# A change to a kernel

A Trainium2 kernel in Tile. Each change is traced through the code before it is run; then its result is given, and at the end why.

## The inputs

From the reference program:

~~~python
D_MODEL = 2048
BATCH = 1
SEQ = 256
DEPTH = 1
ATT_WIDTH = D_MODEL // 2
ATT_HEAD_DIM = 64
ATT_HEADS = ATT_WIDTH // ATT_HEAD_DIM
ATT_KV_HEADS = 4
ATT_KV_WIDTH = ATT_KV_HEADS * ATT_HEAD_DIM
WINDOW = 128
ATT_BLOCK = 128
ML_WIDTH = D_MODEL // 2
ML_HEADS = 4
ML_HEAD_DIM = ML_WIDTH // ML_HEADS
ML_CHUNK = 64
CONV_WIDTH = 4
F_BIAS_LO = 3.0
F_BIAS_HI = 6.0
N_BRANCHES = 2
PEER_HEADS = 8
N_KEYS = 128
N_EXPERTS = N_KEYS * N_KEYS
PEER_KEY_DIM = 128
PEER_TOPK_HALF = 16
PEER_TOPK = 16
PEER_TOKEN_BLOCK = 128
EPS = 1e-6
NEG_INF = -1e30
IN_SIZES = (ATT_WIDTH, ATT_KV_WIDTH, ATT_KV_WIDTH,
            ML_WIDTH, ML_WIDTH, ML_WIDTH, ML_WIDTH, ML_HEADS, ML_HEADS,
            N_BRANCHES * D_MODEL)
IN_WIDTH = sum(IN_SIZES)
F_OFFSET = ATT_WIDTH + 2 * ATT_KV_WIDTH + 4 * ML_WIDTH + ML_HEADS
kernel_name = "hybrid_swa_mlstm_peer_block"
_drawn_inputs = setup_inputs
def setup_inputs(seed: int = 0) -> dict:
    key = jax.random.key(seed)
    ks = jax.random.split(key, 20)
    f32 = jnp.float32
    def nrm(k, shape, scale):
        return jax.random.normal(k, shape, f32) * scale
    Dp = DEPTH
    b_in = nrm(ks[3], (Dp, IN_WIDTH), 0.02)
    b_in = b_in.at[:, F_OFFSET:F_OFFSET + ML_HEADS].add(jnp.linspace(F_BIAS_LO, F_BIAS_HI, ML_HEADS))
    return {
        "x": nrm(ks[0], (BATCH, SEQ, D_MODEL), 1.0),
        "norm_mix_g": 1.0 + nrm(ks[1], (Dp, D_MODEL), 0.02),
        "w_in": nrm(ks[2], (Dp, D_MODEL, IN_WIDTH), D_MODEL ** -0.5),
        "b_in": b_in,
        "conv_w": nrm(ks[4], (Dp, CONV_WIDTH, 2 * ML_WIDTH), CONV_WIDTH ** -0.5),
        "conv_b": nrm(ks[5], (Dp, 2 * ML_WIDTH), 0.02),
        "q_norm_g": 1.0 + nrm(ks[6], (Dp, ATT_HEAD_DIM), 0.02),
        "k_norm_g": 1.0 + nrm(ks[7], (Dp, ATT_HEAD_DIM), 0.02),
        "sinks": nrm(ks[8], (Dp, ATT_HEADS), 0.5),
        "ml_norm_g": 1.0 + nrm(ks[9], (Dp, ML_WIDTH), 0.02),
        "w_proj_att": nrm(ks[10], (Dp, ATT_WIDTH, D_MODEL), ATT_WIDTH ** -0.5),
        "w_proj_ml": nrm(ks[11], (Dp, ML_WIDTH, D_MODEL), ML_WIDTH ** -0.5),
        "w_out": nrm(ks[12], (Dp, D_MODEL, D_MODEL), D_MODEL ** -0.5),
        "norm_ffn_g": 1.0 + nrm(ks[13], (Dp, D_MODEL), 0.02),
        "w_peer_q": nrm(ks[14], (Dp, D_MODEL, PEER_HEADS * 2 * PEER_KEY_DIM), D_MODEL ** -0.5),
        "peer_keys": nrm(ks[15], (Dp, PEER_HEADS, 2, N_KEYS, PEER_KEY_DIM), PEER_KEY_DIM ** -0.5),
        "peer_u": nrm(ks[16], (Dp, N_EXPERTS, D_MODEL), D_MODEL ** -0.5),
        "peer_v": nrm(ks[17], (Dp, N_EXPERTS, D_MODEL), PEER_HEADS ** -0.5),
    }
def setup_inputs(seed=0):
    import zlib
    import numpy as np
    out = dict(_drawn_inputs(seed))
    spreads = {}
    factors = {'norm_mix_g': 2.693,
     'conv_b': 36.402,
     'q_norm_g': 6.733,
     'k_norm_g': 6.597,
     'sinks': 143.628,
     'ml_norm_g': 15.082,
     'norm_ffn_g': 13.741}
    for name, (base, spread) in spreads.items():
        noise = np.random.default_rng([zlib.crc32(name.encode()), seed]).standard_normal(out[name].shape)
        drawn = base * np.exp(spread * noise) if base else spread * noise
        out[name] = __import__('jax').numpy.asarray(drawn.astype(out[name].dtype))
    for name, factor in factors.items():
        out[name] = (out[name] * factor).astype(out[name].dtype)
    return out
~~~

## The kernel

This version passes the check below. Parts that the changes do not touch are left out, as marked.

~~~python
from contextlib import ExitStack
import concourse.bass as bass
import concourse.tile as tile
from concourse import mybir
from concourse._compat import with_exitstack
from concourse.masks import make_identity
F32 = mybir.dt.float32
F32R = mybir.dt.float32r
U32 = mybir.dt.uint32
I32 = mybir.dt.int32
AF = mybir.ActivationFunctionType
OP = mybir.AluOpType
AX = mybir.AxisListType
PSUM = bass.MemoryType.PSUM
DRAM = bass.MemoryType.DRAM
P = 128
T = 256
NT = T // P
D = 2048
KT = D // P
AH, AKV, DH = 16, 4, 64
MH, MD = 4, 256
PH, NK, TOPK = 8, 128, 16
NE = NK
EPS = 1e-6
NEG = -1e30
LOW = -3.0e38
HU = 1024
QU = 512
SP = 32
ND = T - SP
PARTS = P // SP
HD = D // PARTS
ROW = 0.75
@with_exitstack
def hybrid_block_kernel(ctx: ExitStack, tc: tile.TileContext, a, out):
    nc = tc.nc
    V, S, G, PE = nc.vector, nc.scalar, nc.gpsimd, nc.tensor
    cst = ctx.enter_context(tc.tile_pool(name="cst", bufs=1))
    strm = ctx.enter_context(tc.tile_pool(name="strm", bufs=4))
    xx = ctx.enter_context(tc.tile_pool(name="xx", bufs=1))
    dram = ctx.enter_context(tc.tile_pool(name="dram", bufs=1, space=DRAM))
    pmm = ctx.enter_context(tc.tile_pool(name="pmm", bufs=4, space=PSUM))
    psd = ctx.enter_context(tc.tile_pool(name="psd", bufs=4, space=PSUM))
    def pool(stack, name, bufs=1):
        return stack.enter_context(tc.tile_pool(name=name, bufs=bufs, reuse_waits="tile"))
    S.preload_act_table_set("natural_log_exp_and_others")
    ident = cst.tile([P, P], F32, name="ident")
    make_identity(nc, ident)
    ones = cst.tile([P, P], F32, name="ones")
    V.memset(ones, 1.0)
    rb = cst.tile([P, T], F32, name="rb")
    rcol = cst.tile([P, NT], F32, name="rcol")
    gcol = cst.tile([P, 2 * KT], F32, name="gcol")
    nc.sync.dma_start(gcol, a["gcol"])
    def rows(src, n):
        return bass.AP(tensor=src.tensor, offset=src.offset, ap=[[0, P], [1, n]])
    def rsqrt_(dst, src, tmp, n):
        V.tensor_scalar(src, src, 1.0 / n, EPS, op0=OP.mult, op1=OP.add)
        S.activation(dst, src, AF.Ln)
        S.activation(dst, dst, AF.Exp, scale=-0.5)
        V.tensor_mul(tmp, dst, dst)
        V.tensor_mul(tmp, tmp, src)
        V.tensor_scalar(tmp, tmp, -0.5, 1.5, op0=OP.mult, op1=OP.add)
        V.tensor_mul(dst, dst, tmp)
    def sigm(dst, src, nbias=0.0):
        S.activation(dst, src, AF.Exp, scale=-1.0, bias=nbias)
        V.tensor_scalar(dst, dst, 1.0, 1e38, op0=OP.add, op1=OP.min)
        sh = list(dst.shape)
        r = wk.tile(sh, F32, name=f"sr{sh[1]}", bufs=2)
        S.activation(r, dst, AF.Ln)
        S.activation(r, r, AF.Exp, scale=-1.0)
        V.tensor_mul(dst, dst, r)
        V.scalar_tensor_tensor(dst, dst, 2.0, r, op0=OP.subtract, op1=OP.mult, reverse0=True)
    def split(hi, lo, src):
        S.activation(hi, src, AF.Copy)
        V.tensor_sub(lo, src, hi.bitcast(F32))
    def load(src):
        raw = strm.tile([P, HU], F32, name="raw")
        nc.sync.dma_start(raw, src)
        return raw
    def parts_of(raw):
        hi = strm.tile([P, HU], F32R, name="hi", bufs=2)
        lo = strm.tile([P, HU], F32R, name="lo", bufs=2)
        split(hi, lo, raw)
        return hi, lo
    side, later, rows_todo = [], [], []
    pace = [0.0, 0.0]
    row_rate = [0.0]
    def cost(x):
        return x[0] if isinstance(x, tuple) else 1.0
    def tick():
        x = side.pop(0)
        f = x[1] if isinstance(x, tuple) else x
        if callable(f):
            f()
        elif next(f, f) is None:
            side.insert(min(1, len(side)), x)
    def flush():
        while later:
            later.pop(0)()
    def drain():
        flush()
        while side:
            tick()
    def step(parts, consume, rate):
# ... lines 107 to 111 left out
        pace[0] = min(pace[0] + rate, 4.0)
# ... lines 113 to 118 left out
        while side and pace[0] >= cost(side[0]):
            pace[0] -= cost(side[0])
            tick()
    def run(units, rate=1.0):
        ready = None
        for u in units:
            nxt = (parts_of(load(u[0])), u[1])
            if ready:
                step(*ready, rate)
            ready = nxt
        if ready:
            step(*ready, rate)
    def ws_units(src, X, evac, kts=KT):
        st = {}
        per = HU // P
        def consume(h):
            def f(parts):
                if h == 0:
                    st["ps"] = pmm.tile([P, QU], F32, name="mm")
                ps = st["ps"]
                hi, lo = parts
                for j in range(per):
                    k = h * per + j
                    w = slice(j * P, (j + 1) * P)
                    PE.matmul(ps, hi[:, w], X[:, k].rearrange("p s t -> p (s t)"), start=(k == 0), stop=False)
                for j in range(per):
                    k = h * per + j
                    w = slice(j * P, (j + 1) * P)
                    PE.matmul(ps[:, :T], lo[:, w], X[:, k, 0], start=False, stop=(k == kts - 1))
                if h == kts // per - 1:
                    evac(ps)
            return f
        return [(src[:, h * HU:(h + 1) * HU], consume(h)) for h in range(kts // per)]
    def wm_units(src, X, evac, pre):
# ... lines 153 to 155 left out
        def consume(h):
            def f(parts):
                if h == 0:
                    st["ps"] = [pmm.tile([P, QU], F32, name="mm") for _ in range(NT)]
                    pre()
                hi, lo = [[part[:, q * QU:(q + 1) * QU] for q in range(per)] for part in parts]
                todo = [(q, t) for q in range(per) for t in range(NT)]
                for q, t in todo:
                    k = h * per + q
                    ts = slice(t * P, (t + 1) * P)
                    PE.matmul(st["ps"][t], xh[:, k, ts], hi[q], start=(k == 0), stop=False)
                    PE.matmul(st["ps"][t], xl[:, k, ts], hi[q], start=False, stop=False)
                for q, t in todo:
                    k = h * per + q
                    ts = slice(t * P, (t + 1) * P)
                    PE.matmul(st["ps"][t], xh[:, k, ts], lo[q], start=False, stop=(k == KT - 1))
                if h == KT // per - 1:
                    for t in range(NT):
                        evac(t, st["ps"][t])
            return f
        return [(src[:, h * HU:(h + 1) * HU], consume(h)) for h in range(KT // per)]
    def total(dst, a_, b_):
        S.activation(dst, b_, AF.Copy)
        V.tensor_add(dst, a_, dst)
    def finish_norm(acc):
        ps = psd.tile([P, QU], F32, name="sd")
        PE.matmul(ps[:, :T], ones, acc, start=True, stop=True)
        nv = wk.tile([P, T], F32, name="nv", tag="b1", bufs=NB["b1"])
        nsc = wk.tile([P, T], F32, name="nsc", tag="b1", bufs=NB["b1"])
        S.activation(nv, ps[:, :T], AF.Copy)
        rsqrt_(rb, nv, nsc, D)
        pc = psd.tile([P, QU], F32, name="sd")
        for t in range(NT):
            PE.transpose(pc[:, t * P:(t + 1) * P], rb[:, t * P:(t + 1) * P], ident)
        V.tensor_copy(rcol, pc[:, 0:T:P])
    x1d = dram.tile([T, D], F32, name="x1d")
    xgd = dram.tile([P, KT, ND], F32, name="xgd")
    exd = dram.tile([SP, PH * TOPK], F32, name="exd")
    X = xx.tile([P, KT, 2, T], F32R, name="X")
    mixer = ExitStack()
    mg = pool(mixer, "mg", 1)
    acol = mg.tile([P, 2 * KT * 6 + 2 * KT], F32, name="acol")
# ... lines 198 to 203 left out
    at = mg.tile([P, KT // 2, 2, T], F32R, name="at")
    mlx = mg.tile([P, KT // 2, 2, T], F32R, name="mlx")
    sqa = mg.tile([P, T], F32, name="sqa")
    wk = pool(mixer, "wk", 2)
    NB = {"b4": 4, "b2": 3, "b1": 6}
    mixs = ExitStack()
    mix = pool(mixs, "mix", 1)
    nbg = mg.tile([P, 2 * KT], F32, name="nbg")
    def load_x(c):
        xt = wk.tile([P, 4, T], F32, name="xt", tag="b4", bufs=NB["b4"])
        nc.sync.dma_start(xt, a["xT"][:, c * 4:(c + 1) * 4])
        return xt
    def norm_x(c):
        xt = xts[c]
        for j in range(4):
            k = c * 4 + j
            sq = wk.tile([P, T], F32, name="sq", tag="b1", bufs=NB["b1"])
# ... lines 221 to 228 left out
            xg = wk.tile([P, T], F32, name="xg", tag="b1", bufs=NB["b1"])
            V.tensor_scalar(xg, xt[:, j], gcol[:, k:k + 1], None, op0=OP.mult)
            split(X[:, k, 0], X[:, k, 1], xg)
    bgt = mix.tile([2 * MH, 1], F32, name="bgt")
    diff = mix.tile([P, P], F32, name="diff")
    tri = mix.tile([P, P], F32, name="tri")
    mskT = mix.tile([P, P], F32, name="mskT")
    msk = mix.tile([P, 2, P], F32, name="msk")
    sel = mix.tile([MH, MH, P], F32, name="sel")
    snk = mix.tile([P, AH], F32, name="snk")
    def mixer_consts():
        nc.sync.dma_start(bgt, a["bgt"])
        G.iota(diff, pattern=[[1, P]], base=0, channel_multiplier=-1, allow_small_or_imprecise_dtypes=True)
        V.tensor_scalar(tri, diff, 0.0, None, op0=OP.is_ge)
        V.tensor_scalar(mskT, diff, 0.0, NEG, op0=OP.is_lt, op1=OP.mult)
        V.tensor_scalar(msk[:, 0], diff, 0.0, NEG, op0=OP.is_le, op1=OP.mult)
        V.tensor_scalar(msk[:, 1], diff, 0.0, NEG, op0=OP.is_gt, op1=OP.mult)
        V.tensor_copy(sel, ident[:MH, :MH].unsqueeze(2).to_broadcast([MH, MH, P]))
        nc.sync.dma_start(snk, rows(a["sinks"], AH))
    gt = mix.tile([P, NT, 2 * MH], F32, name="gt")
    cc = mix.tile([P, 3, MH], F32, name="cc")
    em = mix.tile([P, NT, MH], F32, name="em")
    mr = [mix.tile([MH, 3, P], F32, name=f"mr{i}") for i in range(2)]
    mrow = mr[1]
    def evac_if(ps):
        rows_ = mix.tile([2 * MH, T], F32, name="ifr")
# ... lines 255 to 257 left out
        S.activation(rows_, rows_, AF.Identity, bias=bgt)
        def turn_gates():
            gps = psd.tile([P, QU], F32, name="sd")
            for t in range(NT):
                PE.transpose(gps[:, t * 8:t * 8 + 8], rows_[:, t * P:(t + 1) * P], ident[:2 * MH, :2 * MH])
            V.tensor_copy(gt, gps[:, 0:16].rearrange("p (t g) -> p t g", g=8))
            side.append(gate_chain())
        later.append(turn_gates)
    def gate_chain():
        fg = gt[:, :, 4:8]
        ig = gt[:, :, 0:4]
        lf = mix.tile([P, NT, MH], F32, name="lf")
        lft = mix.tile([P, NT, MH], F32, name="lft")
        V.tensor_scalar(lft, fg, -1.0, None, op0=OP.mult)
        V.tensor_max(lft, lft, fg)
        S.activation(lft, lft, AF.Exp, scale=-1.0)
        S.activation(lft, lft, AF.Ln, bias=1.0)
        V.tensor_scalar(lf, fg, 0.0, None, op0=OP.min)
        V.tensor_sub(lf, lf, lft)
        yield
        bps = psd.tile([P, QU], F32, name="sd")
# ... lines 279 to 281 left out
        bt = mix.tile([P, NT, MH], F32, name="bt")
# ... lines 283 to 286 left out
        cps = psd.tile([P, QU], F32, name="sd")
# ... lines 288 to 291 left out
        r0 = mix.tile([MH, 1], F32, name="r0")
# ... lines 293 to 304 left out
        mps = psd.tile([P, QU], F32, name="sd")
# ... lines 306 to 309 left out
        S.activation(em, em, AF.Exp, scale=-1.0)
    zqk = mix.tile([P, KT, T + 3], F32, name="zqk")
    G.memset(zqk[:, :, 0:3], 0.0)
    mqk = zqk[:, :, 3:]
    def conv(n):
        z = zqk[:, n]
        ac = wk.tile([P, T], F32, name="ac", tag="b1", bufs=NB["b1"])
        S.activation(ac, z[:, 0:T], AF.Identity, bias=cb[:, n:n + 1], scale=cw[:, n, 0:1])
        for j in range(1, 4):
            V.scalar_tensor_tensor(ac, z[:, j:j + T], cw[:, n, j:j + 1], ac, op0=OP.mult, op1=OP.add)
        e = wk.tile([P, T], F32, name="e", tag="b1", bufs=NB["b1"])
        sigm(e, ac)
        V.tensor_mul(mqk[:, n], ac, e)
    def evac_conv(n):
        def f(ps):
            total(mqk[:, n], ps[:, :T], ps[:, T:])
            V.tensor_mul(mqk[:, n], mqk[:, n], rb)
            later.append(lambda: S.activation(mqk[:, n], mqk[:, n], AF.Identity, bias=bz[:, n:n + 1]))
            side.append(lambda: conv(n))
        return f
# ... lines 330 to 344 left out
    p2 = parts_of(raws[2])
# ... lines 346 to 352 left out
    units = []
# ... lines 354 to 358 left out
    aqk = mix.tile([P, NT, 1280], F32, name="aqk", tag="aqk")
    av = mix.tile([P, NT, 256], F32, name="av")
    v1 = mix.tile([P, NT, MH, MD + 1], F32, name="v1")
    V.memset(v1[:, :, :, MD:MD + 1], 1.0)
    bt_cur = {}
    def pre_bias(b):
        def f():
            t = wk.tile([P, QU], F32, name="bb")
            nc.sync.dma_start(t, rows(a["bm"][b:b + 1], QU))
            bt_cur[b] = t
        return f
# ... lines 370 to 372 left out
            def stt(dst, sl):
                V.scalar_tensor_tensor(dst, ps[:, sl] if len(dst.shape) == 2 else
                                       ps[:, sl].rearrange("p (h d) -> p h d", d=MD),
                                       rcol[:, t:t + 1],
                                       bb[:, sl] if len(dst.shape) == 2 else
                                       bb[:, sl].rearrange("p (h d) -> p h d", d=MD),
                                       op0=OP.mult, op1=OP.add)
# ... lines 380 to 389 left out
    units = []
# ... lines 391 to 393 left out
    NQ = AH + AKV
    ss = mix.tile([P, NT, NQ], F32, name="ss")
    sst = mix.tile([P, NT, NQ], F32, name="sst")
    rq = mix.tile([P, NT, NQ], F32, name="rq")
    for t in range(NT):
        for g in range(5):
            sqt = wk.tile([P, 4, DH], F32, name="sq", tag="b1", bufs=NB["b1"])
# ... lines 401 to 404 left out
    qkT = mg.tile([P, AH // 2 + AKV, T], F32, name="qkT", tag="gA")
    qT = qkT[:, 0:AH // 2]
    kT = qkT[:, AH // 2:]
    for t in range(NT):
        ts = slice(t * P, (t + 1) * P)
        for g in range(4):
            src = aqk[:, t, g * 256:(g + 1) * 256].rearrange("p (h d) -> p h d", d=DH)
            V.tensor_mul(src, src, rq[:, t, g * 4:(g + 1) * 4].unsqueeze(2).to_broadcast([P, 4, DH]))
            ps = psd.tile([P, QU], F32, name="sd")
# ... lines 414 to 417 left out
        kd = wk.tile([P, AKV, 2, DH], F32, name="kd", tag="b2", bufs=NB["b2"])
# ... lines 419 to 421 left out
        ps = psd.tile([P, QU], F32, name="sd")
# ... lines 423 to 425 left out
    def attend(t, g):
# ... lines 427 to 429 left out
        s2 = wk.tile([P, 4, T], F32, name="s2", tag="b4", bufs=NB["b4"])
        for hp in range(2):
            ps = psd.tile([P, QU], F32, name="sd")
# ... lines 433 to 444 left out
        mx = wk.tile([P, 3, 4], F32, name="mx")
# ... lines 446 to 457 left out
        po = psd.tile([P, QU], F32, name="sd")
        blocks = range(k0 // P, NT)
        for kb in blocks:
            pt = psd.tile([P, QU], F32, name="sd")
# ... lines 462 to 464 left out
            pT = wk.tile([P, 4, P], F32, name="pT", tag="b2", bufs=NB["b2"])
# ... lines 466 to 476 left out
    mo = mix.tile([P, NT, MH * MD], F32, name="mo", tag="aqk")
    units = []
# ... lines 479 to 482 left out
    mlg = mix.tile([P, MH * MD], F32, name="mlg")
# ... lines 484 to 489 left out
    def mlstm_head(h):
        pm = psd.tile([P, QU], F32, name="sd")
        PE.matmul(pm[:, 0:T], sel[:, h], mrow[:, 0:NT].rearrange("h t q -> h (t q)"), start=True, stop=True)
        yield
        dT = wk.tile([P, 3, P], F32, name="dT")
# ... lines 495 to 499 left out
        ps = psd.tile([P, QU], F32, name="sd")
# ... lines 501 to 508 left out
        sc = MD ** -0.5
# ... lines 510 to 512 left out
        hv = wk.tile([P, NT, MD], F32, name="hv", tag="b2", bufs=NB["b2"])
        sm = wk.tile([P, 4, NT], F32, name="sm")
        yield
        for t in range(NT):
            pn = psd.tile([P, QU], F32, name="sd")
# ... lines 518 to 531 left out
            sq = wk.tile([P, T], F32, name="sq", tag="b1", bufs=NB["b1"])
# ... lines 533 to 538 left out
        pt = psd.tile([P, QU], F32, name="sd")
# ... lines 540 to 546 left out
    gA = mg.tile([P, KT, T], F32, name="gA", tag="gA")
    def sig(dst, ps, n):
        total(dst, ps[:, :T], ps[:, T:])
        V.tensor_mul(dst, dst, rb)
        later.append(lambda: sigm(dst, dst, nbg[:, n:n + 1]))
    def evac_gA(n):
        return lambda ps: sig(gA[:, n], ps, n)
    gm = {}
    def evac_gM(n):
        def f(ps):
            gm[n] = wk.tile([P, T], F32, name="gm", tag="b1", bufs=NB["b1"])
            sig(gm[n], ps, KT + n)
        return f
    def evac_pA(n):
        def f(ps):
            s = wk.tile([P, T], F32, name="pa", tag="b1", bufs=NB["b1"])
            total(s, ps[:, :T], ps[:, T:])
            V.tensor_mul(gA[:, n], s, gA[:, n])
        return f
    def evac_pM(n):
        def f(ps):
            s = wk.tile([P, T], F32, name="pm", tag="b1", bufs=NB["b1"])
            total(s, ps[:, :T], ps[:, T:])
            V.tensor_mul(gm[n], s, gm[n])
            V.tensor_add(gm[n], gm[n], gA[:, n])
            split(mx_[:, n, 0], mx_[:, n, 1], gm[n])
        return f
    units = []
    for n in range(KT):
        units += ws_units(a["w_g"][n], X, evac_gA(n))
    for n in range(KT):
        units += ws_units(a["w_pa"][n], at, evac_pA(n), kts=KT // 2)
    run(units, 1.0)
    drain()
    mixs.close()
    late = pool(mixer, "late", 1)
    mx_ = late.tile([P, KT, 2, T], F32R, name="mx_")
    units = []
    for n in range(KT + 1):
# ... lines 586 to 590 left out
        units += ws_units(a["w_pm"][n], mlx, evac_pM(n), kts=KT // 2)
    run(units)
    X2 = xx.tile([P, KT, 2, T], F32R, name="X")
    stage = {}
    def turn_x1(n, x1, so):
        pt = psd.tile([P, QU], F32, name="sd")
        for t in range(NT):
            PE.transpose(pt[:, t * P:(t + 1) * P], x1[:, t * P:(t + 1) * P], ident)
        V.tensor_copy(so[:, :, (n % 4) * P:(n % 4 + 1) * P],
                      pt[:, 0:T].rearrange("p (t d) -> p t d", d=P))
        if n % 4 == 3:
            c0 = (n - 3) * P
            nc.sync.dma_start(x1d[:, c0:c0 + QU].rearrange("(t p) d -> p t d", p=P), so)
    def evac_out(n):
        def f(ps):
            if n % 4 == 0:
                stage["x"] = wk.tile([P, 4, T], F32, name="xt", tag="b4", bufs=NB["b4"])
                nc.sync.dma_start(stage["x"], a["xT"][:, n:n + 4])
                stage["o"] = wk.tile([P, NT, QU], F32, name="xo", tag="b4", bufs=NB["b4"])
# ... lines 610 to 612 left out
            sq = wk.tile([P, T], F32, name="sq", tag="b1", bufs=NB["b1"])
            S.activation(sq, x1, AF.Square)
            if n == 0:
                G.tensor_copy(sqa, sq)
            else:
                G.tensor_add(sqa, sqa, sq)
            xg = wk.tile([P, T], F32, name="xg", tag="b1", bufs=NB["b1"])
            V.tensor_scalar(xg, x1, gcol[:, KT + n:KT + n + 1], None, op0=OP.mult)
            split(X2[:, n, 0], X2[:, n, 1], xg)
            S.dma_start(xgd[:, n], xg[:, SP:])
            later.append(lambda so=stage["o"]: turn_x1(n, x1, so))
        return f
    units = []
    for n in range(KT):
        units += ws_units(a["w_o"][n], mx_, evac_out(n))
    run(units)
    flush()
    finish_norm(sqa)
    mixer.close()
    exc = pool(ctx, "exc", 1)
    NS = PH * TOPK
    iot = ones
    G.iota(iot, pattern=[[1, P]], base=0, channel_multiplier=0, allow_small_or_imprecise_dtypes=True)
    gT = exc.tile([P, T], F32, name="gT")
    ngT = exc.tile([P, T], F32, name="ngT")
    i0T = exc.tile([P, T], F32, name="i0T")
    i1T = exc.tile([P, T], F32, name="i1T")
    part = exc.tile([P, 1], F32, name="part")
    for c in range(PARTS):
        V.memset(part[c * SP:(c + 1) * SP], float(c))
    pair = exc.tile([P, SP], F32, name="pair")
    V.tensor_reduce(pair, ident.rearrange("p (c t) -> p t c", c=PARTS), axis=AX.X, op=OP.add)
    NSL = 6
    slab = [exc.tile([P, HD], F32, name=f"slab{j}") for j in range(NSL)]
    NA = 80
    wA = exc.tile([P, NA, ND], F32, name="wA")
    eb = pool(ctx, "eb", 2)
    def load_xg():
        nc.sync.dma_start(wA[:, 0:KT], xgd)
    def norm_xg(c):
        xs = wA[:, 4 * c:4 * c + 4]
        V.tensor_mul(xs, xs, rb[:, SP:].unsqueeze(1).to_broadcast([P, 4, ND]))
    side += [(0.1, load_xg)] + [(1.0, lambda c=c: norm_xg(c)) for c in range(KT // 4)]
    second = []
    tks = ExitStack()
    tk = pool(tks, "tk", 1)
    keysT = tk.tile([P, 2 * PH, NK], F32, name="keysT", tag="keysT")
    nc.sync.dma_start(keysT, a["keysT"])
    sc = tk.tile([P, NT, 2 * PH, NK], F32, name="sc")
    st_ = tk.tile([P, NT, 2 * PH, TOPK], F32, name="st_")
    it_ = tk.tile([P, NT, 2 * PH, TOPK], U32, name="it_")
    itf = tk.tile([P, NT, 2 * PH, TOPK], F32, name="itf")
    def top16(vals, ov, oi):
        V.max(out=ov[:, 0:8], in_=vals)
        V.max_index(oi[:, 0:8], ov[:, 0:8], vals)
        V.match_replace(vals, ov[:, 0:8], vals, LOW)
        V.max(out=ov[:, 8:16], in_=vals)
        V.max_index(oi[:, 8:16], ov[:, 8:16], vals)
    def score(n, q):
        p2 = psd.tile([P, QU], F32, name="sd")
        for t in range(NT):
            PE.matmul(p2[:, t * NK:(t + 1) * NK], q[:, t * P:(t + 1) * P], keysT[:, n], start=True, stop=True)
        S.activation(sc[:, :, n], p2[:, 0:NT * NK].rearrange("p (t k) -> p t k", k=NK), AF.Copy)
        for t in range(NT):
            (side, second)[t].append((1.7, lambda t=t: top16(sc[:, t, n], st_[:, t, n], it_[:, t, n])))
    def evac_q(n):
        def g(ps):
            q = eb.tile([P, T], F32, name="z")
            total(q, ps[:, :T], ps[:, T:])
            V.tensor_mul(q, q, rb)
            later.append(lambda: score(n, q))
        return lambda ps: later.append(lambda: g(ps))
    W = [wA, None]
    def wv(i):
        return W[0][:, i] if i < NA else W[1][:, i - NA]
    done = {"tok": 0, "e": 0}
    def sum_u(i, ps):
        z = eb.tile([P, ND], F32, name="z")
        total(z, ps[:, :ND], ps[:, ND:2 * ND])
        later.append(lambda: act_u(i, z))
    def act_u(i, z):
        k = done["tok"]
        if k < ND:
            S.activation(wv(i)[:, k:], z[:, k:], AF.Gelu)
        if k > 0:
            S.activation(z[:, :k], z[:, :k], AF.Gelu)
            V.tensor_mul(wv(i)[:, :k], wv(i)[:, :k], z[:, :k])
        done["e"] = i + 1
    own = {}
    def u_units(i0, i1):
        st = {}
        per = HU // P
        def consume(i, h):
            def f(parts):
                Xn = own["Xn"]
                if h == 0:
                    st["ps"] = pmm.tile([P, QU], F32, name="mm")
                ps = st["ps"]
                hi, lo = parts
                for j in range(per):
                    k = h * per + j
                    w = slice(j * P, (j + 1) * P)
                    PE.matmul(ps[:, :2 * ND], hi[:, w], Xn[:, k].rearrange("p s t -> p (s t)"),
                              start=(k == 0), stop=False)
                for j in range(per):
                    k = h * per + j
                    w = slice(j * P, (j + 1) * P)
                    PE.matmul(ps[:, :ND], lo[:, w], Xn[:, k, 0], start=False, stop=(k == KT - 1))
                if h == KT // per - 1:
                    later.append(lambda: sum_u(i, ps))
            return f
        return [(a["u"][i][:, h * HU:(h + 1) * HU], consume(i, h)) for i in range(i0, i1) for h in range(KT // per)]
    E0 = 66
    a16 = tk.tile([P, TOPK], F32, name="a16")
    G.iota(a16, pattern=[[1, TOPK]], base=0, channel_multiplier=0, allow_small_or_imprecise_dtypes=True)
    ts_ = tk.tile([P, PH, TOPK], F32, name="ts_")
    po_ = tk.tile([P, PH, TOPK], U32, name="po_")
    ab = tk.tile([P, 2, PH, TOPK], U32, name="ab")
    abf = tk.tile([P, 2, PH, TOPK], F32, name="abf")
    pf = tk.tile([P, PH, TOPK], F32, name="pf")
    iv = tk.tile([P, 3, NS], F32, name="iv")
    gs = tk.tile([P, 2, PH], F32, name="gs")
    NC = 4 * TOPK + 12 * 4
    def pick16(t, h):
        cd = tk.tile([P, NC], F32, name="cd", bufs=2)
        s0, s1 = st_[:, t, 2 * h], st_[:, t, 2 * h + 1]
        for o, a0, a1, nb in ((0, 0, 4, TOPK), (4 * TOPK, 4, TOPK, 4)):
            n = a1 - a0
            V.tensor_tensor(cd[:, o:o + n * nb].rearrange("p (a b) -> p a b", b=nb),
                            s0[:, a0:a1].unsqueeze(2).to_broadcast([P, n, nb]),
                            s1[:, 0:nb].unsqueeze(1).to_broadcast([P, n, nb]), op=OP.add)
        top16(cd, ts_[:, h], po_[:, h])
    def decode(t):
        V.tensor_copy(itf[:, t], it_[:, t])
        V.tensor_scalar(ab[:, 0], po_, 4, None, op0=OP.logical_shift_right)
        V.tensor_scalar(ab[:, 1], po_, 2, None, op0=OP.logical_shift_right)
        V.tensor_copy(abf, ab)
        V.tensor_copy(pf, po_)
        fa, fb = abf[:, 0], abf[:, 1]
        V.scalar_tensor_tensor(fa, fb, -12.0, fa, op0=OP.add, op1=OP.max)
        V.scalar_tensor_tensor(fb, fa, -16.0, pf, op0=OP.mult, op1=OP.add)
        V.scalar_tensor_tensor(pf, fa, -4.0, pf, op0=OP.mult, op1=OP.add)
        V.scalar_tensor_tensor(fb, pf, -48.0, fb, op0=OP.add, op1=OP.max)
    HG = PH // 2
    def lookup(t, c, g):
        hs = slice(g * HG, (g + 1) * HG)
        sh = [P, HG, TOPK, TOPK]
        oh = own["oh"][:, g]
        V.tensor_tensor(oh, abf[:, c, hs].unsqueeze(3).to_broadcast(sh),
                        a16.unsqueeze(1).unsqueeze(1).to_broadcast(sh), op=OP.is_equal)
        src = itf[:, t].rearrange("p (h c) k -> p c h k", c=2)[:, c, hs]
        G.tensor_mul(oh, oh, src.unsqueeze(2).to_broadcast(sh))
        yield
        V.tensor_reduce(iv[:, c, g * HG * TOPK:(g + 1) * HG * TOPK], oh, axis=AX.X, op=OP.add)
    def gates(t):
        gv = iv[:, 2].rearrange("p (h k) -> p h k", k=TOPK)
        V.tensor_sub(gv, ts_, ts_[:, :, 0:1].to_broadcast([P, PH, TOPK]))
        S.activation(gv, gv, AF.Exp)
        V.tensor_reduce(gs[:, 0], gv, axis=AX.X, op=OP.add)
        V.reciprocal(gs[:, 1], gs[:, 0])
        V.tensor_mul(gv, gv, gs[:, 1].unsqueeze(2).to_broadcast([P, PH, TOPK]))
    def turn(t):
        pi = psd.tile([P, QU], F32, name="sd")
        for c in range(3):
            PE.transpose(pi[:, c * P:(c + 1) * P], iv[:, c], ident)
        V.tensor_copy(i0T[:, t * P:(t + 1) * P], pi[:, 0:P])
        V.tensor_scalar(i1T[:, t * P:(t + 1) * P], pi[:, P:2 * P], -1.0, None, op0=OP.mult)
        V.tensor_copy(gT[:, t * P:(t + 1) * P], pi[:, 2 * P:3 * P])
        V.tensor_scalar(ngT[:, t * P:(t + 1) * P], pi[:, 2 * P:3 * P], -1.0, None, op0=OP.mult)
    keep = tc.keep_in_program_order
    tables = {"u": a["ur"], "v": a["v"].rearrange("e (c d) -> (e c) d", d=HD)}
    def turn_to_grid():
        own["Xn"] = xx.tile([P, KT, 2, ND], F32R, name="X")
        for c in range(KT // 4):
            k = slice(4 * c, 4 * c + 4)
            split(own["Xn"][:, k, 0], own["Xn"][:, k, 1], wA[:, k])
    own["x"] = exc.tile([P, HD], F32, name="ox")
    own["ixf"] = slab[NSL - 2][:, 0:NS]
    own["dots"] = exc.tile([P, NS], F32, name="odots")
    own["ix"] = exc.tile([P, NS], U32, name="oix")
    own["zt"] = exc.tile([P, SP], F32, name="ozt")
    def fetch(table, s):
        ix = own["ix"]
        keep(G.indirect_dma_start(out=slab[s % NSL], out_offset=None, in_=tables[table],
                                  in_offset=bass.IndirectOffsetOnAxis(ap=ix[:, s:s + 1], axis=0)))
    def quarter_rows(dst, src):
        for c in range(PARTS):
            G.dma_start(dst[c * SP:(c + 1) * SP], src[:, c * HD:(c + 1) * HD])
    def own_x():
        quarter_rows(own["x"], x1d[0:SP])
        g = a["grow"]
        quarter_rows(slab[NSL - 1], bass.AP(tensor=g.tensor, offset=g.offset, ap=[[0, SP], [1, D]]))
    def own_index():
        V.tensor_mul(own["x"], own["x"], slab[NSL - 1])
        ef = tk.tile([SP, NS], F32, name="ef")
        V.scalar_tensor_tensor(ef, iv[0:SP, 0], float(NK), iv[0:SP, 1], op0=OP.mult, op1=OP.add)
        G.dma_start(exd, ef)
        for c in range(PARTS):
            G.dma_start(own["ixf"][c * SP:(c + 1) * SP], exd)
    def own_rows():
        V.tensor_scalar(own["ixf"], own["ixf"], float(PARTS), part, op0=OP.mult, op1=OP.add)
        V.tensor_copy(own["ix"], own["ixf"])
        for s in range(NSL):
            fetch("u", s)
        rows_todo.extend([lambda s=s: dot(s) for s in range(NS)])
    def dot(s):
        sl = slab[s % NSL]
        (V.scalar_tensor_tensor(sl, sl, 1.0, own["x"], op0=OP.mult, op1=OP.mult,
                                    accum_out=own["dots"][:, s:s + 1]))
        if s + NSL < NS:
            fetch("u", s + NSL)
    def own_weights():
        zt, wt, wgt = own["zt"], slab[0][:, 0:NS], own["dots"]
        zp = psd.tile([P, QU], F32, name="sd")
        PE.matmul(zp[:, 0:SP], own["dots"], pair, start=True, stop=True)
        yield
        V.tensor_mul(zt, zp[:, 0:SP], rb[:, 0:SP])
        S.activation(zt, zt, AF.Gelu)
        V.tensor_mul(wt.rearrange("p (c t) -> p c t", c=PARTS), zt.unsqueeze(1).to_broadcast([P, PARTS, SP]),
                     gT[:, 0:SP].unsqueeze(1).to_broadcast([P, PARTS, SP]))
        yield
        wp = psd.tile([P, QU], F32, name="sd")
        PE.transpose(wp[:, 0:NS], wt, ident)
        V.tensor_copy(wgt, wp[:, 0:NS])
        for s in range(NSL):
            fetch("v", s)
    def add_row(s):
        w = own["dots"][:, s:s + 1]
        if s == 0:
            (V.tensor_scalar(own["x"], slab[0], w, None, op0=OP.mult))
        else:
            (V.scalar_tensor_tensor(own["x"], slab[s % NSL], w, own["x"], op0=OP.mult, op1=OP.add))
        if s + NSL < NS:
            fetch("v", s + NSL)
    def choose():
        own["oh"] = tk.tile([P, 2, HG, TOPK, TOPK], F32, name="oh", tag="keysT")
        for t in range(NT):
            if t:
                side.extend(second)
            side.extend([(1.9, lambda t=t, h=h: pick16(t, h)) for h in range(PH)])
            side.extend([(2.6, lambda t=t: decode(t)), (0.9, lambda t=t: gates(t))])
            side.extend([(1.2, lookup(t, c, g)) for c in range(2) for g in range(2)])
            side.append((1.3, lambda t=t: turn(t)))
            if t == 0:
                side.extend([(1.0, own_index)] + [(1.0, lambda: None)] * 3 + [(0.5, own_rows)])
        own_x()
    def first(f, u):
        def g(parts):
            f()
            u[1](parts)
        return (u[0], g)
    row_rate[0] = 0.5
    dve_order = tc.manual_schedule(engines={mybir.EngineType.DVE})
    dve_order.__enter__()
    units = []
    for n in range(2 * PH):
        units += ws_units(a["w_pq"][n], X2, evac_q(n))
    ue = u_units(0, E0)
    ue[0] = first(turn_to_grid, ue[0])
    ue[2] = first(choose, ue[2])
    run(units + ue, 1.0)
    drain()
    tks.close()
    wpool = pool(ctx, "wpool", 1)
    W[1] = wpool.tile([P, NE - NA, ND], F32, name="wB")
    TG = 4
    def scatter(t0):
        A = eb.tile([P, TG, NK], F32, name="A")
        B = eb.tile([P, TG, NK], F32, name="B")
        V.tensor_tensor(A, iot.unsqueeze(1).to_broadcast([P, TG, NK]),
                        i0T[:, t0:t0 + TG].unsqueeze(2).to_broadcast([P, TG, NK]), op=OP.is_equal)
        for j in range(TG):
            t = t0 + j
            S.activation(B[:, j], iot, AF.Square, bias=i1T[:, t:t + 1])
            S.activation(B[:, j], B[:, j], AF.Relu, bias=gT[:, t:t + 1], scale=ngT[:, t:t + 1])
        yield
        ps = psd.tile([P, TG, NK], F32, name="sd")
        for j in range(TG):
            PE.matmul(ps[:, j], B[:, j], A[:, j], start=True, stop=True)
        yield
        m = done["e"]
        c0 = t0 - SP
        for s, (lo, hi) in enumerate(((0, NA), (NA, NE))):
            for x0, x1, mul in ((lo, min(max(m, lo), hi), True), (max(min(m, hi), lo), hi, False)):
                if x1 <= x0:
                    continue
                dst = W[s][:, x0 - lo:x1 - lo, c0:c0 + TG]
                src = ps[:, :, x0:x1].rearrange("p t i -> p i t")
                if mul:
                    V.tensor_mul(dst, src, dst)
                else:
                    S.activation(dst, src, AF.Copy)
        done["tok"] = c0 + TG
    side += [(0.7, scatter(t0)) for t0 in range(SP, T, TG)]
    left = 2 * (NE - E0) - 6
    row_rate[0] = len(rows_todo) / left
    run(u_units(E0, NE), (ROW * len(rows_todo) + 2.1 * len(side)) / left)
    drain()
    while rows_todo:
        rows_todo.pop(0)()
    NB2 = HU // P
    NR = 8
    EG = 4
    ring = xx.tile([P, NR, 2, ND], F32R, name="X")
# ... lines 917 to 920 left out
    oT = [eb.tile([P, 2, ND], F32, name="oT", tag="AB"[j % 2]) for j in range(NB2 // 2)]
# ... lines 922 to 924 left out
    def load_x1():
        nc.sync.dma_start(x1[0:n0, 0], x1d[SP:P])
        nc.sync.dma_start(x1[:, 1], x1d[P:T])
        for c in range(PARTS):
            nc.sync.dma_start(x1s[c * SP:(c + 1) * SP], x1d[0:SP, c * HD:(c + 1) * HD])
    acc = {}
    def split_w(i):
        e = slice(i % NR, i % NR + EG)
        src = W[0][:, i:i + EG] if i < NA else W[1][:, i - NA:i - NA + EG]
        split(ring[:, e, 0], ring[:, e, 1], src)
    def v_consume(i, h):
        def f(parts):
            if i == 0:
                acc[h] = [(psd, pmm)[j % 2].tile([P, QU], F32, name=("sd", "mm")[j % 2]) for j in range(NB2)]
            if i % EG == 1:
                split_w((i - 1 + EG) % NE)
            hi, lo = parts
            both = ring[:, i % NR].rearrange("p s t -> p (s t)")
            for j in range(NB2):
                PE.matmul(acc[h][j][:, :2 * ND], hi[:, j * P:(j + 1) * P], both, start=(i == 0), stop=False)
            for j in range(NB2):
                PE.matmul(acc[h][j][:, :ND], lo[:, j * P:(j + 1) * P], ring[:, i % NR, 0],
                          start=False, stop=(i == NE - 1))
            if i == NE - 1:
                for j in range(NB2):
                    total(outT[h][j], acc[h][j][:, :ND], acc[h][j][:, ND:2 * ND])
        return f
    def finish(q):
        for t in range(NT):
            n = n0 if t == 0 else P
            pt = (psd, pmm)[t].tile([P, QU], F32, name=("sd", "mm")[t])
            for b in range(4):
                src = outT[q // 2][q % 2 * 4 + b]
                PE.transpose(pt[0:n, b * P:(b + 1) * P], src[:, 0:n] if t == 0 else src[:, n0:], ident)
            o = x1[0:n, t, q * QU:(q + 1) * QU]
            V.tensor_add(o, pt[0:n], o)
            nc.sync.dma_start(out[SP:P, q * QU:(q + 1) * QU] if t == 0 else out[P:T, q * QU:(q + 1) * QU], o)
    def own_out():
        V.tensor_add(own["x"], own["x"], x1s)
        for c in range(PARTS):
            nc.sync.dma_start(out[0:SP, c * HD:(c + 1) * HD], own["x"][c * SP:(c + 1) * SP])
    units = [(a["v"][i * P:(i + 1) * P, h * HU:(h + 1) * HU], v_consume(i, h)) for h in range(2) for i in range(NE)]
    ow = own_weights()
    next(ow), next(ow), next(ow, None)
    split_w(0)
    rows_todo += [lambda s=s: add_row(s) for s in range(NS)]
    row_rate[0] = NS / (len(units) - 12)
    pace[1] = 0.0
    units[NE + 40] = first(load_x1, units[NE + 40])
    units[-3] = first(own_out, units[-3])
    run(units)
    flush()
    assert not rows_todo
    for q in range(4):
        finish(q)
    dve_order.__exit__(None, None, None)
def kernel(**inputs):
    import numpy as np
    import concourse.bacc as bacc
    from concourse.bass_utils import run_bass_kernel_spmd
    z = {k: np.asarray(v)[0] for k, v in inputs.items()}
    cut = np.cumsum([0, 1024, 256, 256, 1024, 1024, 1024, 1024, 4, 4, 4096])
    w, b = z["w_in"], z["b_in"]
    def cols(m, i, j=None):
        return m[..., cut[i]:cut[i + 1 if j is None else j]]
    def stat(m):
        k, n = m.shape
        return np.ascontiguousarray(
            m.reshape(k // P, P, n // P, P).transpose(2, 1, 0, 3)).reshape(n // P, P, k)
    def col(v):
        return v.reshape(-1, P).T
    wt = np.concatenate([cols(w, 0, 3), cols(w, 5, 7)], axis=1)
    bm = np.concatenate([cols(b, 0, 3), cols(b, 5, 7)])
    cw = z["conv_w"]
    acol = np.concatenate([
        col(cols(b, 3, 5)),
        cw.reshape(4, KT, P).transpose(2, 1, 0).reshape(P, KT * 4),
        col(z["conv_b"]),
        col(cols(b, 9)),
        np.tile(z["q_norm_g"], 2)[:, None], np.tile(z["k_norm_g"], 2)[:, None],
        np.zeros((P, 94), np.float32)], axis=1)
    arrays = {
        "xT": z["x"].T.reshape(KT, P, T).transpose(1, 0, 2),
        "gcol": np.concatenate([col(z["norm_mix_g"]), col(z["norm_ffn_g"])], axis=1),
        "acol": acol,
        "w_if": stat(np.pad(cols(w, 7, 9), ((0, 0), (0, P - 8))))[0],
        "bgt": cols(b, 7, 9)[:, None],
        "sinks": z["sinks"][None],
        "mlg": z["ml_norm_g"][None],
        "w_qk": stat(cols(w, 3, 5)),
        "w_g": stat(cols(w, 9)),
        "w_tok": wt.reshape(KT, P, 7, QU).transpose(2, 1, 0, 3).reshape(7, P, KT * QU),
        "bm": bm.reshape(7, QU),
        "w_pa": stat(z["w_proj_att"]),
        "w_pm": stat(z["w_proj_ml"]),
        "w_o": stat(z["w_out"]),
        "w_pq": stat(z["w_peer_q"]),
        "keysT": z["peer_keys"].reshape(2 * PH, NK, P).transpose(2, 0, 1),
        "u": z["peer_u"].reshape(NE, P, KT, P).transpose(0, 3, 2, 1).reshape(NE, P, D),
        "ur": z["peer_u"].reshape(PARTS * NE * P, HD),
        "grow": z["norm_ffn_g"][None],
        "v": z["peer_v"],
    }
    arrays = {k: np.ascontiguousarray(v) for k, v in arrays.items()}
    nc = bacc.Bacc("TRN2", target_bir_lowering=False, num_devices=1)
    aps = {k: nc.dram_tensor(k, v.shape, mybir.dt.from_np(v.dtype), kind="ExternalInput").ap()
           for k, v in arrays.items()}
    o = nc.dram_tensor("out", (T, D), F32, kind="ExternalOutput").ap()
    with tile.TileContext(nc) as tc:
        hybrid_block_kernel(tc, aps, o)
    r = run_bass_kernel_spmd(nc, [arrays], core_ids=[0])
    return r.results[0]["out"].reshape(1, T, D)
~~~

## The check

Each version is built for the chip and then run in the instruction-level simulator with its race detector on. The run must end, and the outputs must be finite and agree with the reference within bounds. A version can fail by a data race, a semaphore race, a deadlock, NaN or inf, wrong values, a read of memory that it has not written, or a refusal by the build. The simulator fills memory that was never written with NaN and refuses most reads of bytes that still belong to an earlier tile. Tile gives a tile its slot at its first write; tiles of one tag take their slots in the order in which the code first writes them, while other ready work may be reordered; a deadlock over slots is found when the kernel is built.

## Change 1, to the kernel above

~~~diff
--- before.py
+++ after.py
@@ -634,7 +634,6 @@
     iot = ones
     G.iota(iot, pattern=[[1, P]], base=0, channel_multiplier=0, allow_small_or_imprecise_dtypes=True)
     gT = exc.tile([P, T], F32, name="gT")
-    ngT = exc.tile([P, T], F32, name="ngT")
     i0T = exc.tile([P, T], F32, name="i0T")
     i1T = exc.tile([P, T], F32, name="i1T")
     part = exc.tile([P, 1], F32, name="part")
@@ -652,7 +651,7 @@
     def norm_xg(c):
         xs = wA[:, 4 * c:4 * c + 4]
         V.tensor_mul(xs, xs, rb[:, SP:].unsqueeze(1).to_broadcast([P, 4, ND]))
-    side += [(0.1, load_xg)] + [(1.0, lambda c=c: norm_xg(c)) for c in range(KT // 4)]
+    load_xg()
     second = []
     tks = ExitStack()
     tk = pool(tks, "tk", 1)
@@ -672,9 +671,13 @@
         p2 = psd.tile([P, QU], F32, name="sd")
         for t in range(NT):
             PE.matmul(p2[:, t * NK:(t + 1) * NK], q[:, t * P:(t + 1) * P], keysT[:, n], start=True, stop=True)
-        S.activation(sc[:, :, n], p2[:, 0:NT * NK].rearrange("p (t k) -> p t k", k=NK), AF.Copy)
-        for t in range(NT):
-            (side, second)[t].append((1.7, lambda t=t: top16(sc[:, t, n], st_[:, t, n], it_[:, t, n])))
+        def take():
+            S.activation(sc[:, :, n], p2[:, 0:NT * NK].rearrange("p (t k) -> p t k", k=NK), AF.Copy)
+            later.append(rank)
+        def rank():
+            for t in range(NT):
+                (side, second)[t].append((1.7, lambda t=t: top16(sc[:, t, n], st_[:, t, n], it_[:, t, n])))
+        later.append(take)
     def evac_q(n):
         def g(ps):
             q = eb.tile([P, T], F32, name="z")
@@ -722,7 +725,7 @@
                     later.append(lambda: sum_u(i, ps))
             return f
         return [(a["u"][i][:, h * HU:(h + 1) * HU], consume(i, h)) for i in range(i0, i1) for h in range(KT // per)]
-    E0 = 66
+    E0 = 58
     a16 = tk.tile([P, TOPK], F32, name="a16")
     G.iota(a16, pattern=[[1, TOPK]], base=0, channel_multiplier=0, allow_small_or_imprecise_dtypes=True)
     ts_ = tk.tile([P, PH, TOPK], F32, name="ts_")
@@ -772,14 +775,14 @@
         V.reciprocal(gs[:, 1], gs[:, 0])
         V.tensor_mul(gv, gv, gs[:, 1].unsqueeze(2).to_broadcast([P, PH, TOPK]))
     def turn(t):
+        later.append(lambda: turn_pe(t))
+    def turn_pe(t):
         pi = psd.tile([P, QU], F32, name="sd")
         for c in range(3):
             PE.transpose(pi[:, c * P:(c + 1) * P], iv[:, c], ident)
         V.tensor_copy(i0T[:, t * P:(t + 1) * P], pi[:, 0:P])
-        V.tensor_scalar(i1T[:, t * P:(t + 1) * P], pi[:, P:2 * P], -1.0, None, op0=OP.mult)
+        V.tensor_copy(i1T[:, t * P:(t + 1) * P], pi[:, P:2 * P])
         V.tensor_copy(gT[:, t * P:(t + 1) * P], pi[:, 2 * P:3 * P])
-        V.tensor_scalar(ngT[:, t * P:(t + 1) * P], pi[:, 2 * P:3 * P], -1.0, None, op0=OP.mult)
-    keep = tc.keep_in_program_order
     tables = {"u": a["ur"], "v": a["v"].rearrange("e (c d) -> (e c) d", d=HD)}
     def turn_to_grid():
         own["Xn"] = xx.tile([P, KT, 2, ND], F32R, name="X")
@@ -793,8 +796,8 @@
     own["zt"] = exc.tile([P, SP], F32, name="ozt")
     def fetch(table, s):
         ix = own["ix"]
-        keep(G.indirect_dma_start(out=slab[s % NSL], out_offset=None, in_=tables[table],
-                                  in_offset=bass.IndirectOffsetOnAxis(ap=ix[:, s:s + 1], axis=0)))
+        G.indirect_dma_start(out=slab[s % NSL], out_offset=None, in_=tables[table],
+                             in_offset=bass.IndirectOffsetOnAxis(ap=ix[:, s:s + 1], axis=0))
     def quarter_rows(dst, src):
         for c in range(PARTS):
             G.dma_start(dst[c * SP:(c + 1) * SP], src[:, c * HD:(c + 1) * HD])
@@ -854,7 +857,7 @@
             side.extend([(1.2, lookup(t, c, g)) for c in range(2) for g in range(2)])
             side.append((1.3, lambda t=t: turn(t)))
             if t == 0:
-                side.extend([(1.0, own_index)] + [(1.0, lambda: None)] * 3 + [(0.5, own_rows)])
+                side.extend([(1.0, own_index)] + [(1.0, lambda: None)] * 4 + [(0.5, own_rows)])
         own_x()
     def first(f, u):
         def g(parts):
@@ -862,15 +865,17 @@
             u[1](parts)
         return (u[0], g)
     row_rate[0] = 0.5
-    dve_order = tc.manual_schedule(engines={mybir.EngineType.DVE})
-    dve_order.__enter__()
+    in_order = tc.manual_schedule()
+    in_order.__enter__()
     units = []
     for n in range(2 * PH):
         units += ws_units(a["w_pq"][n], X2, evac_q(n))
     ue = u_units(0, E0)
     ue[0] = first(turn_to_grid, ue[0])
-    ue[2] = first(choose, ue[2])
-    run(units + ue, 1.0)
+    ue[4] = first(choose, ue[4])
+    for c in range(KT // 4):
+        units[20 + 2 * c] = first(lambda c=c: norm_xg(c), units[20 + 2 * c])
+    run(units + ue, 1.1)
     drain()
     tks.close()
     wpool = pool(ctx, "wpool", 1)
@@ -883,8 +888,7 @@
                         i0T[:, t0:t0 + TG].unsqueeze(2).to_broadcast([P, TG, NK]), op=OP.is_equal)
         for j in range(TG):
             t = t0 + j
-            S.activation(B[:, j], iot, AF.Square, bias=i1T[:, t:t + 1])
-            S.activation(B[:, j], B[:, j], AF.Relu, bias=gT[:, t:t + 1], scale=ngT[:, t:t + 1])
+            G.tensor_scalar(B[:, j], iot, i1T[:, t:t + 1], gT[:, t:t + 1], op0=OP.is_equal, op1=OP.mult)
         yield
         ps = psd.tile([P, TG, NK], F32, name="sd")
         for j in range(TG):
@@ -906,10 +910,9 @@
     side += [(0.7, scatter(t0)) for t0 in range(SP, T, TG)]
     left = 2 * (NE - E0) - 6
     row_rate[0] = len(rows_todo) / left
-    run(u_units(E0, NE), (ROW * len(rows_todo) + 2.1 * len(side)) / left)
-    drain()
-    while rows_todo:
-        rows_todo.pop(0)()
+    row_rate[0] = len(rows_todo) / (left - 4)
+    rate2 = (ROW * len(rows_todo) + 2.1 * len(side)) / left
+    units2 = u_units(E0, NE)
     NB2 = HU // P
     NR = 8
     EG = 4
@@ -964,20 +967,32 @@
         for c in range(PARTS):
             nc.sync.dma_start(out[0:SP, c * HD:(c + 1) * HD], own["x"][c * SP:(c + 1) * SP])
     units = [(a["v"][i * P:(i + 1) * P, h * HU:(h + 1) * HU], v_consume(i, h)) for h in range(2) for i in range(NE)]
+    def begin_v():
+        flush()
+        while side or later:
+            drain()
+        split_w(0)
+    def end_dots():
+        while rows_todo:
+            rows_todo.pop(0)()
+    def begin_rows():
+        rows_todo.extend([lambda s=s: add_row(s) for s in range(NS)])
+        row_rate[0] = NS / (len(units) - 24)
+        pace[1] = 0.0
     ow = own_weights()
-    next(ow), next(ow), next(ow, None)
-    split_w(0)
-    rows_todo += [lambda s=s: add_row(s) for s in range(NS)]
-    row_rate[0] = NS / (len(units) - 12)
-    pace[1] = 0.0
+    units2[-9] = first(end_dots, units2[-9])
+    for j, f in ((-7, lambda: next(ow)), (-5, lambda: next(ow)), (-3, lambda: next(ow, None))):
+        units2[j] = first(f, units2[j])
+    units[0] = first(begin_v, units[0])
+    units[1] = first(begin_rows, units[1])
     units[NE + 40] = first(load_x1, units[NE + 40])
     units[-3] = first(own_out, units[-3])
-    run(units)
+    run(units2 + units, rate2)
     flush()
     assert not rows_todo
     for q in range(4):
         finish(q)
-    dve_order.__exit__(None, None, None)
+    in_order.__exit__(None, None, None)
 def kernel(**inputs):
     import numpy as np
     import concourse.bacc as bacc
~~~

### Trace

1. Hunks, in the diff's order.
 - `ngT` goes from pool `exc` (1 KiB per partition less).
 - `load_xg()` runs at once instead of from `side`; `norm_xg` leaves `side`.
 - `score` splits: matmuls into a `psd` tile `p2`, then `take`, then `rank`, each through `later`.
 - `E0` 66 to 58.
 - `turn` defers to `turn_pe`; `i1T` is no longer negated.
 - `fetch` loses `keep`; one more empty entry before `own_rows`.
 - `manual_schedule` covers all engines; `choose` moves to `ue[4]`; `norm_xg` goes on units 20, 22, 24, 26; rate 1.1.
 - `scatter` builds `B` with one GpSimd `tensor_scalar`.
 - The second u run, its drain, the dots' tail and `own_weights` are folded into `run(units2 + units, rate2)`. The `tile()` calls of `ring` (tag X) and `oT` (tags A, B) now precede that run.

2. `load_xg` and `norm_xg`. `wA[:, 0:KT]` is written by the load, which reads `xgd`; `evac_out` wrote that earlier, and it is a Tile DRAM tile. Units of `w_pq` are 16 × 2 = 32, so indices 20 to 26 exist, and each wrapped `f()` has its own `c=c`. `turn_to_grid` sits on `ue[0]`, position 32, after all four. `act_u(0)`, which overwrites `wA[:, 0]`, follows unit 33. Is `rb` final? `finish_norm(sqa)` is earlier in the text. The order is load, scale, split, overwrite.

3. `score` timing. For n = 15 the last consume is step 31, which queues `g`. If one level of `later` runs per step: `g` 32, `score` 33, `take` 34, `rank` 35. `choose` is at 36, so `second` is full when `side.extend(second)` runs and the last t = 0 `top16` is queued before the first `pick16`. Lines of `step` are left out, but a faster flush only makes this earlier. The move from `ue[2]` to `ue[4]` matches the two added hops.

4. `keysT` and `oh` share a tag with one slot. `oh` is first written in `lookup`, after every `score`; `keysT` is read no later than step 33. Likewise `Xn` (tag X) is first written at step 32, after the w_pq matmuls of units 0 to 31 have been issued. The previous holder's readers come earlier in each case.

5. `turn_pe` reads `iv` one flush later than before. Does t = 1 overwrite `iv` first? After `turn(0)` come `own_index`, four empties, `own_rows`, sixteen `top16` and eight `pick16` before `gates(1)`; with pace capped at 4.0 per step that cannot fit in one step. No overwrite comes between.

6. Suspicion: can `turn(1)` run inside the first `drain()`? That `drain` flushes before it ticks, so `turn_pe(1)` would stay in `later` past `tks.close()`, with `iv` in the closed pool. Count of pace: from step 36, per t: 8 × 1.9 + 2.6 + 0.9 + 8 ticks × 1.2 + 1.3 = 29.6; twice is 59.2. Add `second` 27.2 and 5.5 for the own entries: 91.9. There are 32 + 116 = 148 steps; steps 36 to 147 supply 112 × 1.1 = 123.2, plus about 2.3 carried over. Lines 113 to 118 are left out; if rows are charged `ROW`, about 82 steps × 0.5 × 0.75 = 31 comes off, leaving roughly 122.7 needed against 125.5. The side list empties a few steps before the end, narrowly under that assumption and amply without it; a `turn` in the very last step is still caught by `drain`'s `flush`.

7. Lookup order. Re-insertion at index 1 gives L1a, L2a, L1b, L2b, L3a, L4a, L3b, L4b, `turn`: both reductions of every pair precede `turn`.

8. `scatter`. The old form gave max(0, g − g(iot − i1)²), which is g at equality and 0 at any other integer since g is positive. The new one is (iot == i1)·g with positive `i1T`, and `turn_pe` now stores it positive. `iot` is the `ones` tile after `G.iota`. Operands are all F32 in SBUF with two [P, 1] scalars of one dtype, so GpSimd never meets PSUM, which the Trainium skill's PSUM page forbids to it. The read of `i1T` is of DVE-written bytes, which Tile's semaphores order. Values agree.

9. All engines in program order: is there a slot whose release is later in the text than the write that needs it? `hi`/`lo` with two slots: unit u+1's parts are written before step u, needing u−1's, which was consumed. `raw` has four. `pmm`: one tile per two steps, read by `sum_u` within a step. `A`, `B`: two generators alternate, g1 and g2 both finish matmul before g3 starts. `psd`: two scatter tiles plus a `p2` or `zp`. `zp` lives from `units2[-7]` to `[-5]`; the rate is about 1.4 a step with 0.7 per tick, so four further allocations before its read do not fit. Within the u pass none of these waits points forward.

10. `fetch` without `keep`. The slab's write must follow the `dot` that read it; `fetch("u", s + NSL)` comes right after that `dot`'s DVE instruction, and Tile tracks the overlap. GpSimd order is now held by the wider schedule.

11. Tail of the u pass. `left` is 2 × 70 − 6 = 134, units2 has 140. `row_rate` is remaining/130, and `end_dots` at position 131 pops whatever remains. Then `next(ow)` at 133: matmul over complete `dots`; at 135: `zt` and `wt`, into `slab[0]` whose last dot is done; at 137: transpose, `wgt` overwrites `dots`, six v fetches. The generator has two yields, so the third call ends it. `gT[:, 0:SP]` was written by `turn_pe(0)`.

12. `ring` is requested while `Xn` is still read by units2. Does its one-slot tag lock up? The first write is `split_w(0)` in `begin_v`, on `units[0]`, after all 140 u consumes; the slot is given at that write. `oT` is first written at i = 127, after the last `scatter`. Lines 917 to 924 are partly left out (`x1`, `outT`).

13. `begin_v`. `flush()` comes first, then the `side` loop finishes scatters. Only afterwards does `split_w(0)` read `wA` and `v_consume` take four `psd` and four `pmm` banks. No `psd` tile is needed again until `finish`, since `own_weights` is done, apart from `acc[1]`'s four, taken after `acc[0]` is read. This closes the bank deadlock.

14. Rows of v. `begin_rows` at `units[1]` sets 128/(256 − 24); 128 rows take about 232 steps, ending near 233, before `own_out` at 253 and the assert. `W[1]` columns above 80 get written by `scatter` or by `act_u`'s Gelu before any multiply: at k tokens, `[:, k:]` is Gelu-written and `[:, :k]` was copied there earlier.

15. Weighing. No certain fault appears. The riskiest new access is `ring`'s claim on tag X beside `Xn`, closed by `begin_v` being wrapped on `units[0]`; next is `turn_pe(1)` against `tks.close()`, closed by the pace count with a small margin. The forecast is a pass.

Verdict before the run: it passes the check (chance of passing: 77 in 100).

### Result

The version passed the check. It also gave the right result on a Trainium2 chip.

## Why change 1 passed

A near version deadlocked:

~~~text
DeadlockException: Deadlock detected!
Tile hi_15901 (needed by I-15903, InstActivation from kernel.py::76) is waiting for a slot of tag 'hi' (without tag= or offset=, a tile's tag is its name) of pool 'strm' (bufs=2); all of that tag's slots are held by hi_15838, hi_15873.
Tile sd_15877 (needed by I-15878, InstMatmult from kernel.py::830) is waiting for a slot of tag 'sd' (without tag= or offset=, a tile's tag is its name) of pool 'psd' (bufs=4); all of that tag's slots are held by sd_15844, sd_15846, sd_15848, sd_15850.
[cut]
~~~

From that version to this one:

~~~diff
--- before.py
+++ after.py
@@ -911,4 +911,5 @@
     left = 2 * (NE - E0) - 6
     row_rate[0] = len(rows_todo) / left
+    row_rate[0] = len(rows_todo) / (left - 4)
     rate2 = (ROW * len(rows_todo) + 2.1 * len(side)) / left
     units2 = u_units(E0, NE)
@@ -971,8 +972,8 @@
         while side or later:
             drain()
+        split_w(0)
+    def end_dots():
         while rows_todo:
             rows_todo.pop(0)()
-        split_w(0)
-        row_rate[0] = 0.0
     def begin_rows():
         rows_todo.extend([lambda s=s: add_row(s) for s in range(NS)])
@@ -980,7 +981,9 @@
         pace[1] = 0.0
     ow = own_weights()
-    for j, f in ((0, begin_v), (1, lambda: next(ow)), (3, lambda: next(ow)), (5, lambda: next(ow, None)),
-                 (7, begin_rows)):
-        units[j] = first(f, units[j])
+    units2[-9] = first(end_dots, units2[-9])
+    for j, f in ((-7, lambda: next(ow)), (-5, lambda: next(ow)), (-3, lambda: next(ow, None))):
+        units2[j] = first(f, units2[j])
+    units[0] = first(begin_v, units[0])
+    units[1] = first(begin_rows, units[1])
     units[NE + 40] = first(load_x1, units[NE + 40])
     units[-3] = first(own_out, units[-3])
~~~

The weakest place is the four-slot PSUM tag `sd`. At `i == 0`, `v_consume` takes `acc[h]`, four `psd` tiles and four `pmm` tiles, and holds them until `total(...)` at `i == NE - 1`. Any other `psd` request inside that pass waits on a release that stands later in the order now held for all engines.

The near version made such requests. It ran `begin_v` on `units[0]` and `next(ow)` on `units[1]`, `units[3]` and `units[5]`. The message agrees: `sd_15877`, needed by matmult I-15878, waits while `sd_15844`, `sd_15846`, `sd_15848` and `sd_15850` hold every slot. The waiter is `zp`: line 830, counted through the code with change 1 applied, is its `PE.matmul(zp[:, 0:SP], ...)`. The holders' numbers step by two, as `v_consume` alternates `sd` and `mm` tiles, so they are `acc[0]`'s four. The `hi` wait follows: two parts are loaded, likely for units 1 and 2, and their matmuls stand behind the stuck one.

This version puts the three `next(ow)` calls on `units2[-7]`, `units2[-5]` and `units2[-3]`, with `end_dots` before them on `units2[-9]`. So `zp` and `wp` are finished before `units[0]`. `begin_v` drains the scatters before `acc[0]` is claimed, and the next `psd` request besides `acc` is in `finish`. The rule, that a slot wait must not be for a release that itself has to come after the waiting instruction in an engine's order, comes from the message and the code.

The trace in hindsight. The forecast was right, and step 13 decided it: "No `psd` tile is needed again until `finish`, since `own_weights` is done." Step 11's positions 131, 133, 135 and 137 recount correctly.

Step 9 is false in "two scatter tiles plus a `p2` or `zp`": `p2` is read near step 34 of the first run, and scatters join `side` only after that run's drain, so only `zp` or `wp` can stand beside them. At most two scatter tiles live at once, making three of four slots.

Steps 3, 5, 6 and 14 rested on the left-out part of `step`; step 6 guessed the row charge. Step 12 rested partly on left-out lines, and steps 9 and 10 on `manual_schedule()` covering every engine. The pass settles the `tks.close()` doubt and the `ring` slot for this build.

To carry over. When work that needs a PSUM tile is moved in a kernel whose engines run in program order, count that tag's slots at the new place: a pass that holds all of them until its last step admits no other request of the tag in between.
